# A change to a kernel

A Trainium2 kernel in raw Bass. Each change is traced through the code before it is run; then its result is given, and at the end why.

## The inputs

From the reference program:

~~~python
D_MODEL = 1024
BATCH = 1
SEQ = 512
DEPTH = 2
NSA_HEADS = 8
NSA_KV_HEADS = 2
NSA_GROUP = NSA_HEADS // NSA_KV_HEADS
HEAD_DIM = 64
ROPE_DIMS = HEAD_DIM // 4
ROPE_THETA = 500000.0
CMP_BLOCK = 32
CMP_STRIDE = 16
CMP_HIDDEN = 2 * HEAD_DIM
SLC_BLOCK = 64
SLC_TOPK = 16
WINDOW = 512
Q_BLOCK = 128
SLC_Q_CHUNK = 32
NSA_WIDTH = NSA_HEADS * HEAD_DIM
KV_WIDTH = NSA_KV_HEADS * HEAD_DIM
S5_WIDTH = 256
S5_GROUP_CH = 16
S5_GROUPS = S5_WIDTH // S5_GROUP_CH
S5_STATE = 64
N_BRANCHES = 2
N_EXPERT_GROUPS = 4
EXPERTS_PER_GROUP = 8
N_EXPERTS = N_EXPERT_GROUPS * EXPERTS_PER_GROUP
EXPERT_TOP_K = 2
EXPERT_FF = 512
MOE_BLOCK = 128
RMS_EPS = 1e-6
NEG_BIG = -1e30
IN_COLS = NSA_WIDTH + 6 * KV_WIDTH + 3 * NSA_HEADS + S5_WIDTH + N_BRANCHES * D_MODEL
kernel_name = 'hybrid_nsa_s5_hiermoe_trunk'
~~~

The reference program's inputs, by name, type and shape:

~~~text
x: float32 [1, 512, 1024]
positions: int32 [1, 512]
norm_mix: float32 [2, 1024]
norm_ffn: float32 [2, 1024]
w_in: float32 [2, 1024, 3608]
q_gain: float32 [2, 64]
k_gain: float32 [2, 64]
cmp_k_pos: float32 [2, 32, 64]
cmp_k_w1: float32 [2, 2048, 128]
cmp_k_w2: float32 [2, 128, 64]
cmp_v_pos: float32 [2, 32, 64]
cmp_v_w1: float32 [2, 2048, 128]
cmp_v_w2: float32 [2, 128, 64]
s5_a_re: float32 [2, 16, 64]
s5_a_im: float32 [2, 16, 64]
s5_log_dt: float32 [2, 16]
s5_b_re: float32 [2, 16, 64, 16]
s5_b_im: float32 [2, 16, 64, 16]
s5_c_re: float32 [2, 16, 16, 64]
s5_c_im: float32 [2, 16, 16, 64]
s5_d: float32 [2, 256]
s5_glu: float32 [2, 256, 512]
proj_nsa: float32 [2, 512, 1024]
proj_s5: float32 [2, 256, 1024]
w_out: float32 [2, 1024, 1024]
router_group: float32 [2, 1024, 4]
router_group_bias: float32 [2, 4]
router_expert: float32 [2, 1024, 32]
router_expert_bias: float32 [2, 32]
expert_gate: float32 [2, 32, 1024, 512]
expert_up: float32 [2, 32, 1024, 512]
expert_down: float32 [2, 32, 512, 1024]
~~~

## The kernel

This version passes the check below. Parts that the changes do not touch are left out, as marked.

~~~python
from contextlib import ExitStack
import itertools
import numpy as np
import concourse.bass as bass
from concourse import mybir
F32 = mybir.dt.float32
I32 = mybir.dt.int32
BF16 = mybir.dt.bfloat16
ALU = mybir.AluOpType
ACT = mybir.ActivationFunctionType
AX = mybir.AxisListType
P = 128
D = 1024
S = 512
NT = S // P
KD = D // P
DEPTH = 2
HEADS = 8
KVH = 2
GRP = HEADS // KVH
DH = 64
HALF = 8
NCMP = 31
CSTR = 16
CBLK = 32
NST = 8
# ... lines 27 to 29 left out
CH = 2 * SCH
NE = 32
FF = 512
KF = FF // P
CAP = 64
# ... lines 35 to 48 left out
GATES = [0, 1, 2, 3, 8, 9, 10, 11, 12, 13, 14, 15, 4, 5, 6, 7]
CHUNKS = ([("w_in", C_Q, KD, CW), ("w_in", C_Q + CW, KD, CW), ("w_in", C_KS, KD, CW), ("w_in", C_U, KD, CW),
           ("w_in", C_KC, KD, CW)]
          + [("w_in", C_GA + CW * (g // 2), KD, CW) for g in GATES[::2]]
# ... lines 53 to 55 left out
RING_AT = [0, 1, 2] + [3, 3] + [(c + 2) % NRING for c in range(5, len(CHUNKS))]
# ... lines 57 to 66 left out
FILL = [("gate", i) for i in GATES[:12]] + [("z", m) for m in range(4)] + [("gate", i) for i in GATES[12:]]
FIDX = {g: i for i, g in enumerate(FILL)}
FLEN = [KD if g[0] == "gate" else 2 for g in FILL]
# ... lines 70 to 77 left out
NEAR = [(t, half) for t in range(4) for half in range(2)]
NEAR_BANK = [4, 0, 6, 2]
def fill_steps():
    at = list(itertools.accumulate(x for n in FILL_AT for x in (n, 1)))
    ends = [sum(FLEN[:i + 1]) - FILL_AHEAD for i in range(len(FILL))]
# ... lines 83 to 85 left out
def fills_ending(step):
    return [i for i in range(FILLED, len(FILL)) if FILL_STEP[i] == step]
# ... lines 88 to 90 left out
def head_cols(i):
    return slice((NCMP + 1) * i, (NCMP + 1) * (i + 1))
# ... lines 93 to 96 left out
def trunk(nc, a, out):
    with ExitStack() as ctx:
        def sb(name, shape, dt=F32):
            return ctx.enter_context(nc.sbuf_tensor(name, shape, dt))
        sems = {"mix": [], "exp": []}
        def sem(name, part="mix"):
            s = ctx.enter_context(nc.semaphore(name))
            if part:
                sems[part].append(s)
            return s
        x = sb("x", [P, NT, D])
        h = sb("h", [P, NT, D])
        hT = sb("hT", [P, KD, S])
        raw = h
        mergedT = hT
        spare_slot = sb("spare_slot", [P, KD * FF])
        KB = 256
        arena = sb("arena", [P, 130 * KB])
        decay = sb("decay", [P, NST])
        def view(at_kb, *shape):
            n = int(np.prod(shape))
            v = arena[:, int(at_kb * KB):int(at_kb * KB) + n]
            names = "abcd"[:len(shape)]
            if len(shape) == 1:
                return v
            return v.rearrange(f"p ({' '.join(names)}) -> p {' '.join(names)}", **dict(zip(names, shape)))
        slots = [spare_slot] + [view(k, KD * FF) for k in (114, 0, 16, 32, 48)] + [h.rearrange("p t d -> p (t d)")]
        slots += [view(k, KD * FF) for k in (64, 80)] + [hT.rearrange("p k s -> p (k s)")]
        NSLOT = len(slots)
        BODY = 8
        LOADS = 6 * BODY
        KINDS = ("gate", "up", "down")
        def uses(s):
            return len(range(s, LOADS, NSLOT))
        def last_load(s):
            return s + NSLOT * (uses(s) - 1)
        def slot_of(i):
# ... lines 134 to 139 stand in the diff
        xg = view(96, KD, 2 * CAP)
        xrow = view(100, D + NROOT)
        hid = view(104.25, FF)
        actT = view(106.25, KF, P)
        yslot = view(110, D)
        ytok = [slots[8 + t // 2].rearrange("p (t k d) -> p t k d", t=2, k=2)[:, t % 2] for t in (2, 3, 0, 1)]
        share = spare_slot[:, 0:NT * P].rearrange("p (t c) -> p t c", t=NT)
        share_b = spare_slot[:, NT * P:2 * NT * P].rearrange("p (t c) -> p t c", t=NT)
        diag = spare_slot[:, 3 * NT * P:3 * NT * P + 2 * P].rearrange("p (k c) -> p k c", k=2)
        shareT = spare_slot[:, 2 * NT * P:3 * NT * P].rearrange("p (t c) -> p t c", t=NT)
        ring = [view(8 * i, KD * CW) for i in range(NRING)]
        gates = view(32, 16, S)
        qT = view(64, GRP, S)
        kT = view(72, 2, S)
        w_last = view(64, KD, CW + 24)
        k2 = view(76, 2, KVH + 1, S // 2)
        w1 = view(82, 2, 16, P)
        prob = view(76, 2, GRP, S)
        pT = view(92, 4, S)
        oT = view(100, GRP, S)
        lb = view(100, 2, NST, S5L, CH)
        qn = [view(126 + 2 * t, 512) for t in range(2)] + [view(100 + 2 * t, 512) for t in range(2)]
        s5x = view(100, 2, NST, S5J)
        s5in = view(32, 2, NST, P)
        s5out = view(40, 2, NST, S5L, CH)
        s5w = [view(48 + 4 * i, NST, S5J) for i in range(4)]
        c_rows = view(108, 2, 2, DH)
        kcraw, kcn = (view(108 + i / 2, P) for i in range(2))
        vcs = view(126, 2, P)
        kcT = view(127, KVH, NCMP + 1)
# ... lines 170 to 196 left out
        before = h[:, 2, 0:P]
# ... lines 198 to 251 left out
        y_rows = nc.dram_tensor("y_rows", (2 * S, D), F32, kind="Internal").ap()
        cnt = sb("cnt", [P, 13])
        rounds = sb("rounds", [P, 2], I32)
        bank = ctx.enter_context(nc.psum_tensor("bank", [P, 8, 512], F32))
# ... lines 256 to 266 left out
        exp_chain = sem("exp_chain", "exp")
# ... lines 268 to 297 left out
        fill_evac = sem("fill_evac")
# ... lines 299 to 325 left out
        xt_copied = sem("xt_copied")
        member_ready = sem("member_ready")
        slots_ready = sem("slots_ready")
        table_mm = sem("table_mm")
        table_ready = sem("table_ready", "exp")
        shares_ready = sem("shares_ready", "exp")
        shares_turned = sem("shares_turned", "exp")
        shares_copied = sem("shares_copied", "exp")
        y_blank = sem("y_blank", "exp")
        y_near = sem("y_near", "exp")
        diag_ready = sem("diag_ready", "exp")
        r_exp_in = sem("r_exp_in")
        r_exp = sem("r_exp")
        prefix_mm = sem("prefix_mm")
        rounds_ready = sem("rounds_ready", "exp")
        slot_in = [sem(f"slot_in{i}", "exp") for i in range(NSLOT)]
        gate_free = sem("gate_free", "exp")
        up_free = sem("up_free", "exp")
        down_free = sem("down_free", "exp")
        x_out = sem("x_out", "exp")
        slot_copied = sem("slot_copied", "exp")
        row_copied = sem("row_copied", "exp")
        yslot_free = sem("yslot_free", "exp")
        rows_in = sem("rows_in", "exp")
        xt_done = sem("xt_done", "exp")
        xg_ready = sem("xg_ready", "exp")
        silu_done = sem("silu_done", "exp")
        act_ready = sem("act_ready", "exp")
        at_done = sem("at_done", "exp")
        at_ready = sem("at_ready", "exp")
# ... lines 356 to 361 stand in the diff
        dve_chain = sem("dve_chain")
        N_POOL = 21
        N_IDENT = 9
        EMPTY = 4096
        N_ROUTE_IN = 16 * 6
        N_MIX_IN = 16 * (4 + 2 + 2 + 1)
        N_DVE_CONST = 5
        def last_use(c):
            if c < 3:
                return pj_done, GIDX[("tok", c + 2, NT - 1)] + 1
            if c < 5:
                return pj_done, GIDX[[("u", 1), ("vc", 0)][c - 3]] + 1
            if c < 13:
                return fill_done, FIDX[("gate", GATES[2 * (c - 5) + 1])] + 1
            return merge_mm, KD // 2 if c == 14 else KD
        class Chain:
            def __init__(self, eng, s):
                self.eng, self.s, self.n = eng, s, 0
            def __call__(self, ins):
                ins.then_inc(self.s, 1)
                self.n += 1
                return self.n
            def sync(self, n=None):
                self.eng.wait_ge(self.s, self.n if n is None else n)
            def do(self, ins):
                self(ins)
                self.sync()
        def wait_reg(eng, s, value):
            eng.wait_ge(s, value)
            eng.sem_inc(tick, 1)
# ... lines 392 to 404 left out
        def _(pool):
# ... lines 406 to 409 left out
            step(pool.iota(half_i, [[SCH, 2]], base=0, channel_multiplier=1))
# ... lines 411 to 415 left out
            step(pool.iota(row_i, [[2 * P, NT], [1, 2]], base=-EMPTY, channel_multiplier=2))
            step(pool.iota(iota_i, [[32, 4], [1, 8], [8, 4]], base=0, channel_multiplier=0))
            pool.wait_ge(pool_const, n[0])
            step(pool.affine_select(out=ident[:, :], in_=ident[:, :], compare_op=ALU.not_equal, fill=1.0,
                                    base=0, pattern=[[-1, P]], channel_multiplier=1))
            step(pool.affine_select(out=causal[:, :], in_=causal[:, :], compare_op=ALU.is_ge, fill=BIG,
                                    base=0, pattern=[[-1, P]], channel_multiplier=1))
            step(pool.affine_select(out=before[:, :], in_=before[:, :], compare_op=ALU.is_gt, fill=0.0,
                                    base=0, pattern=[[1, P]], channel_multiplier=-1))
            step(pool.affine_select(out=cmpmask[:, :, :], in_=cmpmask[:, :, :], compare_op=ALU.is_ge, fill=BIG,
                                    base=-(CBLK - 1), pattern=[[P, NT], [-CSTR, NCMP + 1]], channel_multiplier=1))
            step(pool.affine_select(out=some[:, :], in_=some[:, :], compare_op=ALU.is_ge, fill=0.0,
                                    base=-(CBLK - 1), pattern=[[0, 1]], channel_multiplier=1))
# ... lines 429 to 440 left out
            with pool.Fori(0, DEPTH) as l:
# ... lines 442 to 488 left out
                for s in sems["exp"]:
# ... lines 490 to 492 left out
        def _(sp):
            sp.dma_start(x[:, 0, :], a["x"][0][0:P, :]).then_inc(x_tile[0], 16)
            with sp.Fori(0, DEPTH) as l:
                def small(s, dst, src):
                    sp.dma_start(dst, src, allow_slow_non_contiguous=True).then_inc(s, 16)
                def weights(c):
                    name, col, k, n = CHUNKS[c]
                    if chunk_before(c) is not None:
                        sp.wait_ge(*last_use(chunk_before(c)))
                    dst = ring[RING_AT[c]].rearrange("p (k n) -> p k n", k=k)
                    if name == "proj_nsa":
                        src = lay(name, l)[:, col:col + n].rearrange("(j g d) n -> j d g n", j=KVH, g=GRP)
                        for j in range(KVH):
                            for g in range(GRP):
                                sp.dma_start(dst[DH * j:DH * j + DH, g, :], src[j, :, g, :]).then_inc(ring_in[RING_AT[c]], 16)
                    else:
                        src = lay(name, l)[:, col:col + n].rearrange("(k p) n -> p k n", p=P)
                        sp.dma_start(dst, src).then_inc(ring_in[RING_AT[c]], 16)
                enter(sp, mix_clear, l)
# ... lines 512 to 515 left out
                wait_reg(sp, pe_left, l + 1)
                sp.dma_start(w_last, lay("w_in", l)[:, C_KS + CW:C_KS + 2 * CW + 24].rearrange("(k p) n -> p k n", p=P))\
# ... lines 518 to 522 left out
                    small(s5_in, sa[DH * g:DH * g + DH, 2, :], dts[g:g + 1, :].broadcast_to([DH, NST]))
                for i, name in enumerate(("s5_b_re", "s5_b_im")):
                    small(s5_in, sbm[:, i, :, :], lay(name, l).rearrange("(t g) n c -> (g n) t c", g=2))
                for i, name in enumerate(("s5_c_re", "s5_c_im")):
                    small(s5_in, c_rows[:, i, :, :], lay(name, l).rearrange("(k g) c n -> k (g c) n", k=2).rearrange("k p n -> p k n"))
                small(s5_in, sd[0:CH, :], lay("s5_d", l).rearrange("(t c) -> c t", c=CH))
                small(head_in, q_gain[:, :], lay("q_gain", l).partition_broadcast(P))
                small(head_in, k_gain[:, :], lay("k_gain", l).partition_broadcast(P))
                weights(3)
                weights(4)
                for i, c in enumerate("kv"):
                    for m in range(0, CSTR, 8):
                        small(mix_in, w1[:, i, m:m + 8, :],
                              lay(f"cmp_{c}_w1", l).rearrange("(m p) n -> p m n", p=P)[:, m:m + 8, :])
                    small(mix_in, cpos[:, i, :], lay(f"cmp_{c}_pos", l).rearrange("(m e) d -> (e d) m", e=2))
                    small(mix_in, w2[:, i, :], lay(f"cmp_{c}_w2", l))
                small(route_in, g_ffn[:, :], lay("norm_ffn", l).rearrange("(p k) -> p k", p=P))
                small(route_in, w_r[:, :, 0:4], lay("router_group", l).rearrange("(k p) n -> p k n", p=P))
                small(route_in, w_r[:, :, 4:NR], lay("router_expert", l).rearrange("(k p) n -> p k n", p=P))
                small(route_in, b_r[:, 0:4], lay("router_group_bias", l).partition_broadcast(P))
                small(route_in, b_r[:, 4:NR], lay("router_expert_bias", l).partition_broadcast(P))
                small(route_in, g_route[:, :], lay("norm_ffn", l).rearrange("(k p) -> p k", p=P))
                small(mix_in, w_glu, lay("s5_glu", l).rearrange("(k p) n -> p k n", p=P))
                enter(sp, exp_clear, l)
                rows = y_rows.rearrange("(s k) d -> s k d", k=2)
                for k in range(2):
                    sp.dma_start(rows[:, k, :], a["x"][0]).then_inc(y_blank, 16)
                for c in range(5, len(CHUNKS)):
                    weights(c)
                def load(i, pair, last=False):
                    w = a["expert_" + KINDS[i % 6 // 2]]
# ... lines 554 to 560 stand in the diff
                    d.then_inc(slot_in[i % LOADS % NSLOT], 16)
                def freed(i):
                    return {"gate": gate_free, "up": up_free}[KINDS[i % 6 // 2]]
                sp.wait_ge(o_evac, 8)
                for c in range(2):
                    cols = slice(512 * c, 512 * c + 512)
                    sp.dma_start(w_o[:, c], lay("w_out", l)[:, cols].rearrange("(k p) n -> p k n", p=P))\
                      .then_inc(w_o_in[c], 16)
                sp.wait_ge(sT_ready, 2)
                for i in range(2):
                    load(i, 0)
                sp.wait_ge(merged, KD)
                for i in range(2, 7):
                    load(i, i // 6)
                sp.wait_ge(out_mm, 2 * NT - 1)
                load(7, 1)
                sp.wait_ge(out_mm, 2 * NT)
                leave(sp, left_mix)
                sp.wait_ge(x_out, 32 * NT)
                load(8, 1)
                sp.wait_ge(rows_in, 16)
                load(9, 1)
                sp.wait_ge(rounds_ready, 1)
                nb = sp.value_load(rounds[0:1, 0:1], min_val=1, max_val=MAXR)
                earlier = sp.value_load(rounds[0:1, 1:2], min_val=0, max_val=PAIRS * (MAXR - 1))
                def refill(j, base, pair, last=False):
                    i = j % LOADS
                    prev = last_load(i) if j >= LOADS else j - NSLOT
                    if KINDS[prev % 6 // 2] == "down":
                        wait_reg(sp, down_free, base + (prev // 6 + 1))
                    else:
                        done = prev % 2 + 1 if by_halves(prev, last) else 2
                        wait_reg(sp, freed(prev), base * 2 + (prev // 6 * 2 + done))
                    load(i, pair, last)
                with sp.Fori(0, nb * (PAIRS // BODY) - 1) as q:
                    for j in range(NSLOT, LOADS + NSLOT):
                        refill(j, q * BODY, (q * BODY + j // 6) % PAIRS)
                for j in range(NSLOT, LOADS):
                    refill(j, earlier + (PAIRS - BODY), PAIRS - BODY + j // 6, True)
                wait_reg(sp, up_free, earlier * 2 + 2 * (PAIRS - 1))
                wait_reg(sp, y_out, earlier * 16 + 16 * (PAIRS - 1))
                for t in range(NT):
                    sp.dma_start(ytok[t], y_rows[2 * P * t:2 * P * t + 2 * P, :].rearrange("(p k) d -> p k d", k=2))\
                      .then_inc(y_tok[t], 16)
                wait_reg(sp, gate_free, earlier * 2 + 2 * PAIRS)
                leave(sp, left_exp)
            for t in range(NT):
                sp.wait_ge(x_tile[t], 16 * (DEPTH + 1))
                sp.dma_start(out[0][P * t:P * t + P, :], x[:, t, :]).then_inc(out_sem, 16)
            sp.wait_ge(out_sem, 16 * NT)
# ... lines 611 to 614 left out
        def _(pe):
# ... lines 616 to 628 left out
            def mm(dst, pairs, tap=None):
                for i, (w, m) in enumerate(pairs):
                    r = pe.matmul(dst, w, m, start=(i == 0), stop=(i == len(pairs) - 1))
                    if tap is not None and i >= len(pairs) - 4:
# ... lines 633 to 635 left out
            def fill(n):
                for left in range(n, 0, -1):
                    i, k = filled
                    if i == len(FILL):
                        return
                    kind, m = FILL[i]
                    if k == 0 and i:
                        pe.wait_ge(fill_evac, i)
                    if kind == "gate":
                        w = chunk(5 + GATES.index(m) // 2)
# ... lines 646 to 649 left out
                    last = k == FLEN[i] - 1
                    r = pe.matmul(bank[:, FB, :], lhs, rhs, start=(k == 0), stop=last)
                    if last:
                        r.then_inc(fill_done, 1)
                    filled[:] = [i + 1, 0] if last else [i, k + 1]
                return 0
            def group(g, tap=None):
# ... lines 657 to 666 left out
                elif kind in ("kc", "vc"):
# ... lines 668 to 670 left out
                elif kind == "tok" and g[1] == 5:
                    pe.wait_ge(last_in, 16)
                    r = mm(b[:, 0:CW + 24], [(hT[:, k, P * g[2]:P * g[2] + P], w_last[:, k, :]) for k in range(KD)])
                elif kind == "tok":
                    w = chunk(g[1] - 2)
                    r = mm(b[:, 0:CW], [(hT[:, k, P * g[2]:P * g[2] + P], w[:, k, :]) for k in range(KD)], tap)
                elif kind == "hid":
# ... lines 678 to 692 left out
                elif kind == "cmp":
# ... lines 694 to 703 left out
                elif kind == "tq":
# ... lines 705 to 708 left out
                elif kind == "tk":
# ... lines 710 to 713 left out
                elif kind == "tkc":
# ... lines 715 to 717 left out
            def s5_step(g):
# ... lines 719 to 726 left out
                elif kind == "s5l":
# ... lines 728 to 735 left out
                elif kind == "s5k":
# ... lines 737 to 745 left out
                elif kind == "s5v":
# ... lines 747 to 756 left out
                else:
                    pe.wait_ge(states_ready, 2)
                    for k, i in [(s // S5L, s % S5L) for s in range(g[1], g[2])]:
                        cols = slice(S5J * i, S5J * i + S5J)
                        for part in range(3):
                            for j in range(4):
                                t = 4 * k + j
                                w = toep[:, t, i, :] if part == 0 else s5out[:, part - 1, t, i, :]
                                m = us5[:, t, :] if part == 0 else s5x[:, part - 1, t, :]
                                r = pe.matmul(bank[CH * j:CH * j + CH, S5B + k, cols], w, m,
                                              start=(part == 0), stop=(part == 2))
                            if i == S5L - 1 and part == 2:
                                r.then_inc(y_done, 1)
                            if part < 2 or i % 2 == 0:
                                fill(1)
            def scores(n):
# ... lines 773 to 784 left out
                for i in range(4):
                    g, j = 2 * gp + i // 2, i % 2
                    pe.wait_ge(exp_done, 4 * n if UNITS[n - 1][2] == CMPB and i == 0 else 4 * (n - 1) + i + 1)
                    rows = slice(DH * j, DH * j + DH)
                    pe.matmul(bank[:, i, 0:nk], qT[rows, g, P * qt:P * qt + P], keys[rows, :], start=True, stop=False)
# ... lines 790 to 873 left out
            def prefix(t):
                pe.wait_ge(member_ready, t + 1)
                dst = bank[:, 6 + t % 2, 64:64 + NE]
                for i in range(t):
                    pe.matmul(dst, ones_h[:, :], member[:, i, :], start=(i == 0), stop=False)
                r = pe.matmul(dst, before_h[:, :], member[:, t, :], start=(t == 0), stop=True)
# ... lines 880 to 903 left out
                        logits(t - 1, 1)
                    out_part(t, 0, 6, KD)
                    out_part(t, 1, 0, 3)
                    if t:
                        prefix(t - 1)
                    if t == NT - 1:
                        out_part(t, 1, 3, 5)
                        turn_x(t, 0)
                        out_part(t, 1, 5, KD - 1)
                        logits(t, 0)
                        out_part(t, 1, KD - 1, KD)
                    else:
                        out_part(t, 1, 3, KD)
                    if t:
                        tabulate(t - 1)
                t = NT - 1
                turn_x(t, 1)
                logits(t, 1)
                keep_at_work(KEEP[0])
                prefix(t)
                keep_at_work(KEEP[1])
                tabulate(t)
                keep_at_work(KEEP[2])
            def experts(l):
                def turn_rows():
                    for k in range(KD):
                        r = pe.transpose(bank[:, k // 4, P * (k % 4):P * (k % 4) + P],
                                         xrow[:, k:D:KD], ident[:, :])
                        if k % 4 == 3:
                            r.then_inc(xt_done, 1)
# ... lines 934 to 941 stand in the diff
                            w = slot_of(first + e)[:, k, cols] if half is None else half_of(first + half)[:, e, k % (n // 2), cols]
                            r = pe.matmul(dst[CAP * e:CAP * e + CAP, :], moving[:, k, CAP * e:CAP * e + CAP], w,
                                          start=(k == 0), stop=(k == n - 1))
                    return r
                def pair(pp, base, last):
                    it = base + pp
                    def landed(*loads):
# ... lines 949 to 962 stand in the diff
                    if last:
                        pe.wait_ge(shares_ready, 1)
                        for t in range(NT):
                            r = pe.transpose(bank[:, 7, P * t:P * t + P], share[:, t, :], ident[:, :])
                        r.then_inc(shares_turned, 1)
                        keep_turning(1)
                    else:
                        wait_reg(pe, rows_in, it * 16 + 32)
                        turn_rows()
                    wait_reg(pe, act_ready, it + 1)
                    for f in range(KF):
                        r = pe.transpose(bank[:, 6, P * f:P * f + P], hid[:, f:FF:KF], ident[:, :])
                    r.then_inc(at_done, 1)
# ... lines 976 to 988 stand in the diff
                turn_rows()
                pe.wait_ge(rounds_ready, 1)
                nb = pe.value_load(rounds[0:1, 0:1], min_val=1, max_val=MAXR)
                earlier = pe.value_load(rounds[0:1, 1:2], min_val=0, max_val=PAIRS * (MAXR - 1))
                with pe.Fori(0, nb * (PAIRS // BODY) - 1) as q:
                    for pp in range(BODY):
                        pair(pp, q * BODY, False)
                for pp in range(BODY):
                    pair(pp, earlier + (PAIRS - BODY), pp == BODY - 1)
                pe.wait_ge(shares_copied, 1)
                for t, half in NEAR:
                    by_products = l == DEPTH - 1 and t == NT - 1
                    if t == 0:
                        wait_reg(pe, y_ready, earlier * 2 + (2 * PAIRS + 1 + half))
                    r = pe.matmul(bank[:, NEAR_BANK[t] + half, :], shareT[:, t, :], yslot[:, 512 * half:512 * half + 512],
                                  start=True, stop=not by_products)
                    if by_products:
                        pe.wait_ge(y_tok[t], 16)
                        pe.wait_ge(diag_ready, 2)
                        for k in range(2):
                            r = pe.matmul(bank[:, NEAR_BANK[t] + half, :], diag[:, k, :],
                                          ytok[t][:, k, 512 * half:512 * half + 512], start=False, stop=(k == 1))
                    r.then_inc(y_near, 1)
                    if l + 1 < DEPTH and (t, half) == NEAR[-2]:
                        enter(pe, mix_clear, l + 1)
                        turn(0)
            pe.wait_ge(pool_const, N_IDENT)
            pe.wait_ge(dve_const, 1)
            for i in range(4):
                pe.matmul(bank[:, 3, :], ident[:, :], bbw.rearrange("p i t c -> p (i t c)"), start=True, stop=True)
# ... lines 1019 to 1021 left out
            for l in range(DEPTH):
# ... lines 1023 to 1037 left out
                group(("u", 0))
                group(("u", 1))
                s5_step(("s5c", 0))
                for c in range(2, 6):
                    group(("tok", c, 2))
                group(("kc", 0))
                s5_step(("s5l", 0))
                group(("vc", 0), tap=0)
                group(("tok", 2, 3), tap=4)
                for c in range(3, 6):
                    group(("tok", c, 3))
                s5_step(("s5v", 0))
                for t in range(NT):
                    group(("tq", t))
                    group(("tk", t))
                    fill(1)
                group(("hid", 0))
                s5_step(("s5y", 0, 1))
                group(("cmp", 0))
                group(("cmp", 1))
                s5_step(("s5y", 1, S5L))
                group(("tkc", 0))
                s5_step(("s5y", S5L, 2 * S5L))
                assert filled == [FILLED, FILL_AHEAD % KD]
                pe.wait_ge(pj_evac, len(GROUPS))
                pe.wait_ge(gelu_done, 1)
                scores(0)
                for n in range(len(UNITS)):
                    fill(FILL_AT[n])
                    if n + 1 < len(UNITS):
# ... lines 1068 to 1074 stand in the diff
                leave(pe, left_mix)
                enter(pe, exp_clear, l)
                experts(l)
                leave(pe, left_exp)
                pe.sem_inc(pe_left, 1)
        @block.scalar
        def _(act):
            def square(l, t):
                act.wait_ge(x_tile[t], 16 * (l + 1))
                if t:
                    act.wait_ge(norm["mix", "sums"], t)
                act.activation(squares, x[:, t, :], ACT.Square, accum_out=stat[:, 0, t:t + 1])\
                   .then_inc(norm["mix", "sums"], 1)
            def root(t):
                act.wait_ge(norm["mix", "mean"], t + 1)
                act.activation(stat[:, 2, t:t + 1], stat[:, 1, t:t + 1], ACT.Sqrt).then_inc(norm["mix", "root"], 1)
            def ffn_square(t, c):
                act.wait_ge(x_mixed, 2 * t + c + 1)
                act.activation(junk, x[:, t, 512 * c:512 * c + 512], ACT.Square, accum_out=halves[:, c, t:t + 1])\
                   .then_inc(norm["ffn", "sums"], 1)
            def ffn_norm(t):
                ffn_square(t, 0)
                for c in range(2 if t < NT - 1 else 1):
                    act.wait_ge(xt_turned, 2 * t + c + 1)
                    if t >= 2:
                        act.wait_ge(logit_mm, t - 1)
                    act.activation(xT[:, t % 2, 4 * c:4 * c + 4, :].rearrange("p k t -> p (k t)"), bank[:, 4 + c, :], ACT.Copy)\
                       .then_inc(xt_copied, 1)
                act.wait_ge(norm["ffn", "sums"], 2 * t + 1)
                ffn_square(t, 1)
# ... lines 1105 to 1109 left out
            def evac(g):
# ... lines 1111 to 1119 left out
                elif kind in ("kc", "vc"):
                    o = 1 if kind == "vc" else 0
                    for hh in range(KVH):
                        rows = slice(DH * hh, DH * hh + DH)
                        for e in range(2):
                            r = act.activation(k2[DH * e:DH * e + DH, o, hh, :], b[rows, e:S:2], ACT.Copy)
                elif kind == "tok":
# ... lines 1127 to 1129 left out
                elif kind == "hid":
# ... lines 1131 to 1134 left out
                elif kind == "cmp":
# ... lines 1136 to 1142 left out
                elif kind == "tq":
                    r = act.activation(qT[:, :, P * g[1]:P * g[1] + P], b.rearrange("p (g t) -> p g t", g=GRP), ACT.Copy,
                                       scale=-SCALE)
                elif kind == "tk":
                    r = act.activation(kT[:, :, P * g[1]:P * g[1] + P],
                                       b[:, 0:2 * P].rearrange("p (g t) -> p g t", g=2), ACT.Copy)
                elif kind == "tkc":
                    for hh in range(KVH):
                        rows = slice(DH * hh, DH * hh + DH)
                        r = act.activation(kcT[rows, hh, 0:NCMP], b[rows, 0:NCMP], ACT.Copy)
                r.then_inc(pj_evac, 1)
            def qk_roots(t):
                cols = slice(16 * t, 16 * t + 16) if t < NT else slice(64, 66)
                act.wait_ge(qk_mean, t + 1)
                act.activation(qstat[:, 2, cols], qstat[:, 1, cols], ACT.Sqrt).then_inc(qk_root, 1)
            def evac_fill(i):
                act.wait_ge(fill_done, i + 1)
                kind, m = FILL[i]
                if kind == "gate":
                    r = act.activation(gates[:, m, :], bank[:, FB, :], ACT.Tanh, scale=0.5)
                elif m < 2:
# ... lines 1164 to 1166 left out
                r.then_inc(fill_evac, 1)
# ... lines 1168 to 1175 left out
            def exp(n, i):
# ... lines 1177 to 1209 left out
            for l in range(DEPTH):
# ... lines 1211 to 1266 left out
                for i in range(4):
                    exp(0, i)
                for n in range(len(UNITS)):
# ... lines 1270 to 1274 left out
                    for i in range(4):
                        if n + 1 < len(UNITS):
                            exp(n + 1, i)
# ... lines 1278 to 1295 left out
                with act.Fori(0, nb * PAIRS) as it:
# ... lines 1297 to 1299 left out
                    act.activation(actT.rearrange("p a b -> p (a b)"), bank[:, 6, :], ACT.Copy).then_inc(at_ready, 1)
# ... lines 1301 to 1307 left out
        def _(dve):
# ... lines 1309 to 1315 left out
            def reduce_angle(link, src, k, sin_in, cos_in, last):
                link.do(TS(k, src, 1.0 / TWO_PI, ROUND, ALU.mult, ALU.add))
                link.do(TS(k, k, ROUND, None, ALU.subtract))
                link.do(STT(sin_in, k, -PI_1, src, ALU.mult, ALU.add))
# ... lines 1320 to 1324 left out
                TS(cos_in, cos_in, PI_MAX, -PI_MAX, ALU.min, ALU.max).then_inc(last, 1)
                TS(sin_in, sin_in, PI_MAX, -PI_MAX, ALU.min, ALU.max).then_inc(last, 1)
# ... lines 1327 to 1350 left out
            def scale_tile(t):
                col = slice(t, t + 1)
# ... lines 1353 to 1365 left out
            for l in range(DEPTH):
# ... lines 1367 to 1403 left out
                for i, op in ((0, ALU.subtract), (1, ALU.add)):
                    for g in range(2):
                        rows = slice(DH * g, DH * g + DH)
                        link(TT(bbw[rows, i, :, SCH * g:SCH * g + SCH], bbt[rows, 2 * i, :, :], bbt[rows, 2 * i + 1, :, :], op))
# ... lines 1408 to 1440 left out
                def sums_qk(t):
                    if t < NT:
                        rows, cols, width, src = slice(0, P), slice(16 * t, 16 * t + 16), D, raw[:, t, :]
                        dve.wait_ge(pj_evac, GIDX[("tok", 5, t)] + 1)
                    else:
                        rows, cols, width, src = slice(0, NCMP), slice(64, 66), P, kcraw[0:NCMP, :]
                        dve.wait_ge(pj_evac, GIDX[("cmp", 0)] + 1)
                    do(TT(sq[rows, 0:width], src, src, ALU.mult))
                    do(dve.tensor_reduce(qstat[rows, 0, cols], sq[rows, 0:width].rearrange("p (n d) -> p n d", d=DH),
                                         AX.X, ALU.add))
                    TS(qstat[:, 1, cols], qstat[:, 0, cols], 1.0 / DH, EPS, ALU.mult, ALU.add).then_inc(qk_mean, 1)
                    dve.wait_ge(qk_root, t + 1)
                    do(dve.reciprocal(qstat[:, 0, cols], qstat[:, 2, cols]))
                def turned(x, rows, col, slot):
                    n = int(np.prod(x.shape[1:-1]))
                    x1, x2 = x[..., 0:HALF], x[..., HALF:2 * HALF]
                    tab = [y[rows, col, :] for y in (cost, sint)]
# ... lines 1458 to 1460 left out
                    tmp = [rtmp[rows, i, slot:slot + n, :] for i in range(4)]
# ... lines 1462 to 1464 left out
                def rope(parts, rows, col):
                    parts = [turned(x, rows, col, slot) for x, slot in parts]
                    for x1, x2, c, s, tmp in parts:
# ... lines 1468 to 1470 left out
                    for x1, x2, c, s, tmp in parts:
# ... lines 1472 to 1474 left out
                def norm_qk(t):
# ... lines 1476 to 1486 left out
                    rope([(Q, 0), (K, 8)], slice(0, P), t)
# ... lines 1488 to 1523 left out
                def place_taps():
                    dve.wait_ge(taps_done, 1)
                    for i in range(S5L):
                        for b in range(i, S5L):
                            d = b - i
                            dst = toep[CH * (S5L - 1 - i):CH * (S5L - i), :, b, :]
                            src = bank[CH * d:CH * d + CH, S5B, 0:NST * CH].rearrange("p (t c) -> p t c", t=NST)
                            r = TT(dst, src, dmat[0:CH], ALU.add) if d == 0 else dve.tensor_copy(dst, src)
                            r.then_inc(taps_ready, 1)
                def double(k, src):
                    link(TT(v(T1), ts(src), ts(src), ALU.mult))
                    do(STT(ts(k), tc(src), 2.0, ts(src), ALU.mult, ALU.mult))
# ... lines 1536 to 1585 left out
                rope([(K3, 0)], slice(0, NCMP), NT)
# ... lines 1587 to 1589 left out
                def gate_s5():
                    dve.wait_ge(fill_evac, FIDX[("z", 3)] + 1)
# ... lines 1592 to 1609 left out
                    s = rscale[:, n % 2, :]
                    dve.wait_ge(exp_done, 4 * n + 4)
                    do(dve.reciprocal(s, rsum[:, n % 2, :]))
                    gv = gsig[:, qt, :].rearrange("p (j g b) -> p g j b", j=KVH, g=GRP)[:, 2 * gp:2 * gp + 2, :, br]
                    do(TT(s.rearrange("p (g j) -> p g j", g=2), s.rearrange("p (g j) -> p g j", g=2), gv, ALU.mult))
                    if br == CMPB and qt == 0:
                        do(TS(s, s, some[:, 0:1], None, ALU.mult))
                    if br == CMPB:
                        pr = prob[:, n % 2, 0, 0:P].rearrange("p (i c) -> p i c", i=4)
                        TT(pr, pr, bc(s, NCMP + 1), ALU.mult).then_inc(p_ready, 4)
                        return
                    for i in range(4):
                        pr = prob[:, n % 2, i, 0:nk]
                        TS(pr, pr, s[:, i:i + 1], None, ALU.mult).then_inc(p_ready, 1)
                def evac_prob(n, kt):
                    c = first_tr(n) + kt
                    dve.wait_ge(tr_done, c + 1)
                    if c >= 4:
                        dve.wait_ge(pv_done, c - 3)
                    dve.tensor_copy(pT[:, c % 4, :], bank[:, 5, :]).then_inc(evac_dve, 1)
                for i in range(4):
                    maximum(0, i)
                for n in range(len(UNITS)):
                    weigh(n)
                    for i in range(4):
                        if n + 1 < len(UNITS):
                            maximum(n + 1, i)
                        if i % 2 and key_tiles(UNITS[n]) > i:
                            evac_prob(n, i)
                    if n == GATE_S5_AT:
# ... lines 1640 to 1645 stand in the diff
                    TT(mergedT[:, m, :], gates[:, m, :], gates[:, 8 + m, :], ALU.add).then_inc(merged, 1)
                V = lambda i: rs[:, i, :]
                FIRST, RANK, ROUND_, PAIR, B_, A_, H64, T0_, T1_ = range(9)
                def mix_in_x(t, c):
                    dve.wait_ge(out_mm, 2 * t + c + 1)
                    xv = x[:, t, 512 * c:512 * c + 512]
                    STT(xv, bank[:, c, :], 0.5, xv, ALU.mult, ALU.add).then_inc(x_mixed, 1)
                def rstd(t):
                    dve.wait_ge(norm["ffn", "sums"], 2 * t + 2)
                    do(TT(stat[:, 1, t:t + 1], halves[:, 0, t:t + 1], halves[:, 1, t:t + 1], ALU.add))
                    TS(stat[:, 1, t:t + 1], stat[:, 1, t:t + 1], 1.0 / D, EPS, ALU.mult, ALU.add).then_inc(norm["ffn", "mean"], 1)
                    dve.wait_ge(norm["ffn", "root"], t + 1)
                    dve.reciprocal(row_root[:, t, :], stat[:, 2, t:t + 1].broadcast_to([P, NROOT])).then_inc(norm["ffn", "rstd"], 1)
                    dve.wait_ge(norm["ffn", "rstd"], t + 1)
                def choose(t):
                    L = lg[:, t, :]
                    g4 = lambda ap: ap.rearrange("p (g e) -> p g e", g=4)
                    dve.wait_ge(logit_mm, t + 1)
                    do(STT(L, bank[:, 6 + t % 2, 0:NR], row_root[:, t, 0:1], b_r[:, :], ALU.mult, ALU.add))
                    def first_max(src, n, top, first):
                        do(dve.tensor_reduce(top, src, AX.X, ALU.max))
                        do(STT(rt[:, 4, 0:n], src, top, desc[:, 0:n], ALU.is_equal, ALU.mult))
                        do(dve.tensor_reduce(first, rt[:, 4, 0:n], AX.X, ALU.max))
                    first_max(L[:, 0:4], 4, rs[:, 0, t:t + 1], rs[:, 1, t:t + 1])
                    do(TS(rt[:, 0, 0:4], desc[:, 0:4], rs[:, 1, t:t + 1], 1.0, ALU.is_equal, ALU.subtract))
                    do(STT(g4(rt[:, 1, :]), bc(rt[:, 0, 0:4], 8), BIG, g4(L[:, 4:NR]), ALU.mult, ALU.add))
                    tops, first = rt[:, 6, 0:8], [place[:, FIRST, t, k:k + 1] for k in range(2)]
                    do(dve.max(tops, rt[:, 1, :]))
                    for k in range(2):
                        n = link(STT(rt[:, 4 + k, :], rt[:, 1, :], tops[:, k:k + 1], desc[:, :], ALU.is_equal, ALU.mult))
                    link(dve.tensor_copy(rs[:, 2:4, t], tops[:, 0:2]))
                    link.sync(n)
                    do(dve.tensor_reduce(first[0], rt[:, 4, :], AX.X, ALU.max))
                    n = link(STT(rt[:, 5, :], desc[:, :], first[0], rt[:, 5, :], ALU.not_equal, ALU.mult))
                    link(TS(rt[:, 2, :], desc[:, :], first[0], None, ALU.is_equal))
                    link.sync(n)
                    do(dve.tensor_reduce(first[1], rt[:, 5, :], AX.X, ALU.max))
                    do(TS(rt[:, 3, :], desc[:, :], first[1], None, ALU.is_equal))
# ... lines 1684 to 1765 left out
                def gain_rows(q):
                    TT(xg[:, 4 * q:4 * q + 4, :], bank[:, q, :].rearrange("p (k c) -> p k c", k=4),
# ... lines 1768 to 1787 left out
                for t in range(NT):
                    for k, dst in enumerate((share, share_b)):
                        late(TS(dst[:, t, :], iota_f[:, :], place[:, B_, t, k:k + 1], w_near[:, t, k:k + 1],
# ... lines 1791 to 1797 left out
                def add_far(t, *ks):
                    for k in ks or range(2):
# ... lines 1800 to 1863 left out
~~~

## The check

Each version is built for the chip and then run in the instruction-level simulator with its race detector on. The run must end, and the outputs must be finite and agree with the reference within bounds. A version can fail by a data race, a semaphore race, a deadlock, NaN or inf, wrong values, a read of memory that it has not written, or a refusal by the build. The simulator fills memory that was never written with NaN and refuses most reads of bytes that still belong to an earlier tile. The race detector takes semaphore waits and drains, with what follows from them, as order. Queue order serves between TensorE's matmuls and transposes, except in the row-tile case below; on another engine it does not order a compute instruction's write after an earlier compute instruction's read, whatever the distance. It also counts as data races, when nothing orders them, two engines on one PSUM bank and 32-partition quadrant, reads included; two matmuls from different row tiles of one tiling mode into one bank and quadrant; and two Pool instructions in which different Q7 cores both read or both write the same 16 partitions, the cores being counted from each operand's start partition. A wait on an engine's compute instruction covers its earlier compute instructions. Most reads of SBUF or PSUM bytes last written under another tensor's name are refused, padding included.

## Change 1, to the kernel above

~~~diff
--- before.py
+++ after.py
@@ -134,6 +134,8 @@
             return slots[i % LOADS % NSLOT].rearrange("p (k n) -> p k n", k=KF if KINDS[i % 6 // 2] == "down" else KD)
         def by_halves(i, last):
             return i < 2 or (last and i >= LOADS - 4)
+        def by_quarters(i, last):
+            return last and i in (LOADS - 3, LOADS - 1)
         def half_of(i):
             return slot_of(i).rearrange("p (e k) n -> p e k n", e=2)
         squares = view(100, D)
@@ -356,6 +358,7 @@
         y_ready = sem("y_ready", "exp")
         y_out = sem("y_out", "exp")
         half_done = sem("half_done", "exp")
+        quarter_in = {i: sem(f"quarter_in{i}", "exp") for i in (LOADS - 3, LOADS - 1)}
         comb_step = sem("comb_step", "exp")
         y_tok = [sem(f"y_tok{i}", "exp") for i in range(NT)]
         act_chain = sem("act_chain")
@@ -554,7 +557,11 @@
                     if by_halves(i % LOADS, last):
                         n = KD * FF // 2
                         src = w[bass.ds(l * NE + 2 * pair, 2), :, :].rearrange("o (p k) n -> p o (k n)", p=P)
-                        d = sp.dma_start(half_of(i).rearrange("p e k n -> p e (k n)"), src[:, :, n * (i % 2):n * (i % 2) + n])
+                        dst, src = half_of(i).rearrange("p e k n -> p e (k n)"), src[:, :, n * (i % 2):n * (i % 2) + n]
+                        if by_quarters(i % LOADS, last):
+                            sp.dma_start(dst[:, :, 0:n // 2], src[:, :, 0:n // 2]).then_inc(quarter_in[i % LOADS], 16)
+                            dst, src = dst[:, :, n // 2:n], src[:, :, n // 2:n]
+                        d = sp.dma_start(dst, src)
                     else:
                         src = w[bass.ds(l * NE + 2 * pair + i % 2, 1), :, :]
                         d = sp.dma_start(slot_of(i), src.rearrange("o (p k) n -> p (o k) n", p=P))
@@ -934,8 +941,8 @@
                 def keep_turning(n):
                     for i in range(n):
                         pe.matmul(bank[:, i % 2, 0:CW], ident[:, :], w_r.rearrange("p k n -> p (k n)")[:, 0:CW], start=True, stop=True)
-                def both(dst, moving, first, cols, n, half=None, second_half=None):
-                    for k in range(n) if half is None else range(n // 2 * half, n // 2 * half + n // 2):
+                def both(dst, moving, first, cols, ks, n, half=None, second_half=None):
+                    for k in ks:
                         if k == n // 2 and second_half is not None:
                             wait_reg(pe, xg_ready, second_half)
                         for e in range(2):
@@ -949,14 +956,27 @@
                         for i in loads:
                             s = i % NSLOT
                             wait_reg(pe, slot_in[s], base * (16 * uses(s) // BODY) + 16 * (i // NSLOT + 1))
+                    def landed_part(i, part):
+                        if part == 0:
+                            pe.wait_ge(quarter_in[i], 16)
+                        else:
+                            landed(i)
                     def matrix(dst, first, free, second_half=None):
                         if by_halves(first, last):
                             for half in range(2):
-                                landed(first + half)
-                                both(dst, xg, first, slice(0, FF), KD, half, second_half).then_inc(free, 1)
+                                parts = 2 if by_quarters(first + half, last) else 1
+                                for part in range(parts):
+                                    if parts == 2:
+                                        landed_part(first + half, part)
+                                    else:
+                                        landed(first + half)
+                                    n = KD // 2 // parts
+                                    k = KD // 2 * half + n * part
+                                    r = both(dst, xg, first, slice(0, FF), range(k, k + n), KD, half, second_half)
+                                r.then_inc(free, 1)
                         else:
                             landed(first, first + 1)
-                            both(dst, xg, first, slice(0, FF), KD, None, second_half).then_inc(free, 2)
+                            both(dst, xg, first, slice(0, FF), range(KD), KD, None, second_half).then_inc(free, 2)
                     wait_reg(pe, xg_ready, it * 3 + 2)
                     matrix(bank[:, 2, :], 6 * pp, gate_free, it * 3 + 4)
                     matrix(bank[:, 3, :], 6 * pp + 2, up_free)
@@ -976,13 +996,19 @@
                     if last:
                         keep_turning(3)
                     wait_reg(pe, at_ready, it + 1)
-                    for rows in range(2) if last else (None,):
-                        landed(*((6 * pp + 4, 6 * pp + 5) if rows is None else (6 * pp + 4 + rows,)))
+                    steps = [(0, range(0, 2)), (1, range(2, 3)), (1, range(3, 4))] if last else [(None, range(KF))]
+                    for rows, ks in steps:
+                        if rows is None:
+                            landed(6 * pp + 4, 6 * pp + 5)
+                        elif rows == 0:
+                            landed(6 * pp + 4)
+                        else:
+                            landed_part(6 * pp + 5, ks[0] - 2)
                         for half in range(2):
-                            if rows != 1:
+                            if ks[0] == 0:
                                 wait_reg(pe, y_ready, it * 2 + (1 + half))
-                            r = both(bank[:, 4 + half, :], actT, 6 * pp + 4, slice(512 * half, 512 * half + 512), KF, rows)
-                            if half == 0 and rows != 0:
+                            r = both(bank[:, 4 + half, :], actT, 6 * pp + 4, slice(512 * half, 512 * half + 512), ks, KF, rows)
+                            if half == 0 and ks[-1] == KF - 1:
                                 r.then_inc(half_done, 1)
                     r.then_inc(down_free, 1)
                 pe.wait_ge(rows_in, 16)
@@ -1068,7 +1094,6 @@
                         scores(n + 1)
                     values(n)
                 fill(FLEN[0] * len(FILL))
-                pe.wait_ge(fill_evac, len(FILL))
                 pe.wait_ge(sT_ready, 2)
                 merge()
                 project_out_and_route()
@@ -1640,6 +1665,8 @@
                         gate_s5()
                 for m in range(KD):
                     dve.wait_ge(merge_mm, m + 1)
+                    if m == GATES[-2]:
+                        dve.wait_ge(fill_evac, len(FILL))
                     o = 2 * (m % 2)
                     link(STT(gates[:, m, :], gates[:, m, :], 1.0, bank[:, o, :], ALU.add, ALU.mult))
                     do(STT(gates[:, 8 + m, :], gates[:, 8 + m, :], 1.0, bank[:, o + 1, :], ALU.add, ALU.mult))
~~~

### Trace

1. Hunks in order.
 - `by_quarters(i, last)` is true for loads 45 and 47 of the last round (LOADS = 6*8 = 48).
 - `quarter_in` adds two semaphores under "exp".
 - `load` splits one half-load DMA into two for those loads; the first increments `quarter_in`, the second the old `slot_in`.
 - `both` takes an explicit `ks` range.
 - `landed_part` is new; `matrix` runs parts for banks 2 and 3.
 - The down product (banks 4, 5) runs three steps in the last pair.
 - PE loses `pe.wait_ge(fill_evac, len(FILL))` before `merge()`.
 - DVE gains that wait at `m == GATES[-2]`, which is m = 6.

2. Which loads split? `load(i, pair, last)` has last=True only from `for j in range(NSLOT, LOADS)`, so i = j = 10..47. `by_halves` holds for 44..47 there. 45 % 6 // 2 = 1 is up; 47 % 6 // 2 = 2 is down; both are odd, the second half. The early `load(0..9)` calls and the Fori refills have last=False, so `by_quarters` is false. Each quarter semaphore thus gets exactly 16 per layer.

3. Do the bytes match? n = KD*FF//2 = 2048. For load 45, `half_of` is [128, 2, 4, 512], flattened to [128, 2, 2048]. The first DMA writes 0:1024, rows k = 0,1 for both e; the second writes 1024:2048, rows 2,3. For load 47 the view is [128, 2, 2, 1024]; the first DMA writes row 0, the second row 1. The source was already cut to `n * (i % 2)` and takes the same sub-slices, so shapes agree at [128, 2, 1024]. Both are plain DMAs from SP without cast.

4. Is the slot free before the first quarter? `refill` does its `wait_reg` on gate_free, up_free or down_free before calling `load`, so both DMAs follow it. Load 45 goes to slot 5 (prev 35, a down load); load 47 to slot 7 (prev 37, a gate load). The two DMAs write disjoint bytes and need no order between them.

5. PE up product, last pair: pp = 7, `first` = 44.
 - half 0: `by_quarters(44)` is false, parts = 1, `landed(44)`, n = 4, range(0,4) from half_of(44).
 - half 1: parts = 2. Part 0 waits `quarter_in[45]` >= 16, range(4,6); k % 4 = 0,1, the first DMA's rows. Part 1 does `landed(45)`: slot 5, 16*(45//10+1) = 80 above base, range(6,8), rows 2,3.
 - `landed(45)` counts only the second DMA, but part 0 already waited for the first on its own semaphore. The Trainium skill's DMA page says only the full 16 on a semaphore shows that the data has landed; separate semaphores meet that.
 - start falls at k=0, stop at k=7. `r.then_inc(free, 1)` sits in the half loop, so up_free still rises by 2.

6. Other trips through `matrix`. pp = 0 with last False: gate loads 0,1 by halves, parts = 1, ranges (0,4) and (4,8); `k == n // 2` = 4 still triggers the `second_half` wait. Middle pairs, and gate 42 in the last, take the else branch with range(8) and one increment of 2. All are as before.

7. Down product. Normal pair: `[(None, range(4))]`, landed on both loads, y_ready for each half since ks[0]==0, half_done at half 0 since ks[-1]==3. Last pair:
 - step (0, 0..1): `landed(46)`, waits y_ready, start at k=0 in banks 4 and 5.
 - step (1, 2): `quarter_in[47]`, k % 2 = 0.
 - step (1, 3): `landed_part(47, 1)`, slot_in[7], k % 2 = 1, stop, half_done once after bank 4.
 - down_free goes on the bank 5 matmul of the final step.
 
 Do interleaved groups clear each other? Banks 4 and 5 differ, and e = 0/1 write partitions 0-63 and 64-127. The skill's PSUM page makes the zero region one bank by written quadrants, so each group is cleared only at its own k=0.

8. Can the clear of `quarter_in` race? The pool loop `for s in sems["exp"]` includes it. PE waits on both before `leave(pe, left_exp)`, so the increments are in by then. How Pool orders the clear is left out, but these semaphores join the same list and the PE leave follows both waits. The total semaphore count cannot be formed from printed lines; two are added.

9. The removed PE wait. Which evacuations lose their order? FILL order: gates 0-3, 8-15 (0..11), z (12..15), then gates 4,5,6,7 at 16..19. DVE merging m = 4 and 5 reads `gates[:, 4, :]` and `gates[:, 5, :]` before its new wait at m = 6; `gate_s5` covers only fill_evac 16. Is that a race with ACT's Tanh? In `fill`, `if k == 0 and i: pe.wait_ge(fill_evac, i)`: opening fill 19 needs fill_evac >= 19, so gates 4, 5 and 6 (16, 17, 18) have been written before PE goes on. `merge` is after that on PE, and DVE's `merge_mm` wait carries the order. Gate 7 (19) is the only one uncovered; DVE waits for 20 at m = 6, before m = 7.

10. Bank FB. ACT may still be reading FB for fill 19 while PE merges. DVE's `bank[:, o, :]` and `o + 1` put merge in banks 0..3. Fills accumulate across `scores(n)`, which overwrites banks 0..3, so FB is none of these. It is not 5 either, which `evac_prob` reads. Could `project_out_and_route` reach FB early? Products land in banks 0, 1 as `mix_in_x` reads them; the later users `turn_x` (4, 5) and `logits` (6, 7) belong to tiles whose products need mergedT rows 6 and 7. Those come after `merged` 7, which follows DVE's wait for 20. The waits inside `out_part` are left out but unchanged.

11. Other things the wait protected. mergedT aliases hT: DVE's row writes follow merge_mm, after fill 19's reads on PE. Loads into slots 4, 5 (over gates) wait `merged` KD, now after fill_evac 20. Any order merge got on oT from ACT via the old wait rests on left-out lines; `o_evac` exists for that. Banks 0..3: the last `values(n)` consumes probabilities, which follow `exp_done`.

12. Deadlock? DVE at m = 6 waits for ACT's evacuation of fill 19, whose matmul PE issues before merge. Formerly PE needed that evacuation before any merge, so ACT cannot be waiting on merge there. DVE leaves the mix part after this wait, so fill_evac is not cleared under it.

13. No fault found. The riskiest access is DVE's read of gates 4 and 5 before the moved wait, closed by `pe.wait_ge(fill_evac, i)` at i = 19 together with `dve.wait_ge(merge_mm, m + 1)`. A pass is expected; the remaining doubt lies in the unseen bodies of `merge` and `out_part`.

Verdict before the run: it passes the check (chance of passing: 88 in 100).

### Result

The version passed the check. It also gave the right result on a Trainium2 chip.

## Why change 1 passed

A near version failed with a semaphore race:

~~~text
SemaphoreRace: PE (I-4713) waits for semaphore $203 slot_in5 >= 160, which can be met by SP (I-1238) (incremented it to 160) and also by SP (I-1243) (incremented it to 176): on hardware the wait may pass after either.
~~~

From that version to this one:

~~~diff
--- before.py
+++ after.py
@@ -359,4 +359,5 @@
         y_out = sem("y_out", "exp")
         half_done = sem("half_done", "exp")
+        quarter_in = {i: sem(f"quarter_in{i}", "exp") for i in (LOADS - 3, LOADS - 1)}
         comb_step = sem("comb_step", "exp")
         y_tok = [sem(f"y_tok{i}", "exp") for i in range(NT)]
@@ -559,5 +560,5 @@
                         dst, src = half_of(i).rearrange("p e k n -> p e (k n)"), src[:, :, n * (i % 2):n * (i % 2) + n]
                         if by_quarters(i % LOADS, last):
-                            sp.dma_start(dst[:, :, 0:n // 2], src[:, :, 0:n // 2]).then_inc(slot_in[i % LOADS % NSLOT], 16)
+                            sp.dma_start(dst[:, :, 0:n // 2], src[:, :, 0:n // 2]).then_inc(quarter_in[i % LOADS], 16)
                             dst, src = dst[:, :, n // 2:n], src[:, :, n // 2:n]
                         d = sp.dma_start(dst, src)
@@ -952,8 +953,13 @@
                 def pair(pp, base, last):
                     it = base + pp
-                    def landed(*loads, part=0):
+                    def landed(*loads):
                         for i in loads:
                             s = i % NSLOT
-                            wait_reg(pe, slot_in[s], base * (16 * uses(s) // BODY) + 16 * (i // NSLOT + 1 + part))
+                            wait_reg(pe, slot_in[s], base * (16 * uses(s) // BODY) + 16 * (i // NSLOT + 1))
+                    def landed_part(i, part):
+                        if part == 0:
+                            pe.wait_ge(quarter_in[i], 16)
+                        else:
+                            landed(i)
                     def matrix(dst, first, free, second_half=None):
                         if by_halves(first, last):
@@ -961,5 +967,8 @@
                                 parts = 2 if by_quarters(first + half, last) else 1
                                 for part in range(parts):
-                                    landed(first + half, part=part)
+                                    if parts == 2:
+                                        landed_part(first + half, part)
+                                    else:
+                                        landed(first + half)
                                     n = KD // 2 // parts
                                     k = KD // 2 * half + n * part
@@ -992,6 +1001,8 @@
                         if rows is None:
                             landed(6 * pp + 4, 6 * pp + 5)
+                        elif rows == 0:
+                            landed(6 * pp + 4)
                         else:
-                            landed(6 * pp + 4 + rows, part=max(ks[0] - 2, 0))
+                            landed_part(6 * pp + 5, ks[0] - 2)
                         for half in range(2):
                             if ks[0] == 0:
~~~

The weakest place is the split of loads 45 and 47: two DMAs in flight, and PE starts on the first piece alone.

The line that keeps it right is `.then_inc(quarter_in[i % LOADS], 16)`, read by `pe.wait_ge(quarter_in[i], 16)`. Each quarter semaphore has one incrementer per layer and is cleared with the "exp" list.

The near version put both pieces on `slot_in`. For load 45 (slot 5) the wait is 10·base + 80, so the printed 160 fits base 8. I-1238 raises `slot_in5` to 160 and I-1243 to 176, so the message says either may meet PE's `>= 160`. The rule comes from the message, and the Trainium skill's DMA page agrees: two in-flight DMAs sharing a semaphore can fill each other's count. Load 47 on `slot_in7` had the same form, likely the same fault, though the message does not name it.

The moved `fill_evac` wait holds by code. Opening fill 19 needs `pe.wait_ge(fill_evac, i)` at 19, so gates 4, 5 and 6 are written before `merge()`. DVE's own wait for 20 at m = 6 covers gate 7.

The trace in hindsight. The forecast was right, by the right cause. Step 5 decided it for the loads: `quarter_in[45]` for the first piece, `slot_in` for the second, separate semaphores. That is exactly the difference from the near version. Step 9 decided the moved wait, with 19 evacuations covering gates 4 to 6 and 20 covering gate 7. Recounted: load 45 uses slot 5 with 80 above the base term, load 47 slot 7, and `len(FILL)` is 20.



Steps 8, 10 and 11 rested partly on left-out lines: Pool's clear and the semaphore total, the bank `FB`, and the bodies of `merge` and `out_part`. The pass settles those doubts for the simulator, and the right result on a chip was reported separately. Step 13 ranked the gate read riskiest; the near run shows the quarter semaphores mattered as well.

To carry over. When one DMA is split so that a consumer can start on the first piece, check that the piece waited for alone has its own semaphore, or that the second piece's increment is ordered after the first's or after the wait, since otherwise a count shared with the second in-flight piece does not tell which one landed. When a wait moves to another engine, list which values an earlier, smaller wait still covers.
